# A change to a kernel

A Trainium2 kernel in raw Bass. Each change is traced through the code before it is run; then its result is given, and at the end why.

## The inputs

From the reference program:

~~~python
D_MODEL = 1024
BATCH = 1
SEQ = 256
DEPTH = 2
DEC_BATCH = 8
DEC_SEQ = 4
PAST_LEN = 1024
PAGE_SIZE = 128
N_EVEN = (DEPTH + 1) // 2
N_ODD = DEPTH // 2
HD_A = 64
D_A = D_MODEL // 2
H_A = D_A // HD_A
MOBA_BLOCK = 256
MOBA_TOPK = 3
Q_CHUNK = 16
N_BUCKETS = 32
MAX_DISTANCE = 128
C_CONV = D_MODEL // 2
CONV_W = 31
D_IN_EVEN = 3 * D_A + 2 * C_CONV
D_MIX_EVEN = D_A + C_CONV
D_GM = D_MODEL
GM_CHUNK = 128
G_C = 8
CG = D_GM // G_C
N_MEM = 256
H_X = 4
HD_X = D_MODEL // H_X
N_EXPERTS = 16
N_GROUPS = 4
EPG = N_EXPERTS // N_GROUPS
TOP_K = 2
D_FF = 512
ALPHA = (2 * DEPTH) ** 0.25
BETA = (8 * DEPTH) ** -0.25
LN_EPS = 1e-5
kernel_name = 'hybrid_moba_conv_gmlp_moe_decoder_step'
~~~

The reference program's inputs, by name, type and shape:

~~~text
x_prompt: float32 [1, 256, 1024]
x_sample: float32 [8, 4, 1024]
cache_k: float32 [1, 80, 128, 8, 64]
cache_v: float32 [1, 80, 128, 8, 64]
state_conv: float32 [1, 8, 30, 512]
cache_mem_k: float32 [2, 8, 256, 4, 256]
cache_mem_v: float32 [2, 8, 256, 4, 256]
page_table: int32 [8, 8]
mem_prompt: float32 [1, 256, 1024]
rel_bias: float32 [32, 8]
w_in_even: float32 [1, 1024, 2560]
conv_w: float32 [1, 31, 512]
conv_b: float32 [1, 512]
conv_ln_g: float32 [1, 512]
conv_ln_b: float32 [1, 512]
w_out_even: float32 [1, 1024, 1024]
w_in_odd: float32 [1, 1024, 2048]
sgu_ln_g: float32 [1, 1024]
sgu_ln_b: float32 [1, 1024]
sgu_w: float32 [1, 8, 128, 128]
sgu_b: float32 [1, 8, 128]
w_out_odd: float32 [1, 1024, 1024]
w_xq: float32 [2, 1024, 1024]
w_xkv: float32 [2, 1024, 2048]
w_xo: float32 [2, 1024, 1024]
w_router: float32 [1024, 16]
router_bias: float32 [16]
w_exp_gate: float32 [2, 16, 1024, 512]
w_exp_up: float32 [2, 16, 1024, 512]
w_exp_down: float32 [2, 16, 512, 1024]
ln_g: float32 [2, 3, 1024]
ln_b: float32 [2, 3, 1024]
~~~

## The kernel

This version passes the check below. Parts that the changes do not touch are left out, as marked.

~~~python
from contextlib import ExitStack
import numpy as np
import concourse.bass as bass
from concourse import mybir
ALU = mybir.AluOpType
ACT = mybir.ActivationFunctionType
X = mybir.AxisListType.X
F32 = mybir.dt.float32
I32 = mybir.dt.int32
P = 128
D = 1024
SEQ = 256
DB, DS = 8, 4
NTOK = SEQ + DB * DS
S0 = SEQ
DEPTH = 2
# ... lines 17 to 20 left out
CC, CW = 512, 31
NB_BUCKET, MAXDIST = 32, 128
NMEM, HX, HDX = 256, 4, 256
NE, NG, EPG, DFF = 16, 4, 4, 512
FT = D // P
ALPHA = (2 * DEPTH) ** 0.25
EPS = 1e-5
NEG = -1e30
# ... lines 29 to 38 stand in the diff
    n = np.maximum(n, 0)
    half = NB_BUCKET // 2
    nf = np.maximum(n, 1).astype(np.float32)
# ... lines 42 to 44 left out
def shape_constants():
    c = np.zeros((P, NCONST), np.float32)
    c[:, C_ID:C_ID + P] = np.eye(P)
    row = np.arange(P)
    b4, q = row // 32, row % 4
    for g in range(2):
        for b in range(DB):
            for j in range(DS):
                seen = (b == 4 * g + b4) & (j <= q)
                c[:, C_OWN + 32 * g + 4 * b + j] = np.where(seen, 0.0, NEG)
    c[:, C_IDX:C_IDX + 4] = np.arange(1, 5)
# ... lines 56 to 61 stand in the diff
        t[32 * j + bucket(n)[n >= 0], T_OH4 + np.arange(380)[n >= 0]] = 1
        k = np.arange(PAST)
        t[32 * j + bucket(PAST + j - k), T_OHS + k] = 1
# ... lines 65 to 74 stand in the diff
        u += [("K", 4 * g + b) for b in range(4)] + [("V", 4 * g + b) for b in range(4)]
    for l in range(DEPTH):
# ... lines 77 to 85 left out
def tile_order():
    t = []
    def add(stage, n, owners):
        t.extend((stage, i, owners[i % len(owners)]) for i in range(n))
# ... lines 90 to 114 left out
    for l in range(DEPTH):
# ... lines 116 to 137 left out
        for b in range(4, 8):
            add(f"xkt{l}{b}", 4, "vs")
        add(f"xspt{l}1", 1, "v")
        add(f"xo{l}", 8, "v")
# ... lines 142 to 155 stand in the diff
    return t
PTPO = [("pt", 0), ("pt", 1), ("pt", 2), ("pt", 3), ("po", 0), ("pt", 4), ("pt", 5), ("po", 1),
        ("pt", 6), ("pt", 7), ("po", 2), ("po", 3)]
XPTPO = [("xpt", 0), ("xpt", 1), ("xpo", 0), ("xpt", 2), ("xpo", 1), ("xpt", 3), ("xpo", 2), ("xpo", 3)]
# ... lines 160 to 166 stand in the diff
    UIDX = {u: i for i, u in enumerate(units)}
    tiles = tile_order()
    TIDX = {(s, i): n for n, (s, i, _) in enumerate(tiles)}
    OWNER = [o for _, _, o in tiles]
    CUM = {"v": [0], "s": [0]}
# ... lines 172 to 174 left out
    with ExitStack() as ctx:
        def sb(name, shape, dt=F32):
            return ctx.enter_context(nc.sbuf_tensor(name, shape, dt))
        def sem(name):
            return ctx.enter_context(nc.semaphore(name))
        ring = sb("ring", [P, SLOTS, UNIT])
        xT = sb("xT", [P, FT, NTOK])
        zT = sb("zT", [P, FT, NTOK])
        mixT = sb("mixT", [P, FT, NTOK])
        qT = sb("qT", [P, FT, NTOK])
# ... lines 185 to 198 stand in the diff
        psN = ctx.enter_context(nc.psum_tensor("psN", [P, 512], F32))
        psV = ctx.enter_context(nc.psum_tensor("psV", [P, 512], F32))
        def view(off, *shape):
            n = int(np.prod(shape))
            v = arena[:, off:off + n]
            if len(shape) == 2:
                return v.rearrange("p (a b) -> p a b", b=shape[1])
            if len(shape) == 3:
                return v.rearrange("p (a b c) -> p a b c", b=shape[1], c=shape[2])
            return v
        ident = cst[:, C_ID:C_ID + P]
# ... lines 210 to 218 left out
        xtok = view(7168, 3, 1024)
# ... lines 220 to 225 left out
        SBIAS = view(15160, 1024)
        OBIAS = view(16184, 2, 32)
# ... lines 228 to 233 stand in the diff
        XPTS = view(512, 2, 128)
# ... lines 235 to 238 left out
        XPT = view(10240, 2, 512)
# ... lines 240 to 251 stand in the diff
        WLD = view(12800, 8, 128)
        BSG = view(13824, 8, 128)
        WBD = arena[0:32, 14848:15104].rearrange("p (g t) -> p g t", g=8)
# ... lines 255 to 258 left out
        acc_full = sem("acc_full")
        emptied = {"v": sem("emptied_by_dve"), "s": sem("emptied_by_act")}
# ... lines 261 to 266 left out
        in_misc = sem("in_router_bias")
        in_pages = sem("in_pages")
        ones_set = sem("ones_set")
# ... lines 270 to 282 left out
        squared = sem("squared")
        std_ready = sem("std_ready")
        scaled = sem("scaled")
        x_ready = sem("x_ready")
# ... lines 287 to 292 left out
        sq_v = sem("v_squared")
        std_v = sem("v_std")
        scl_v = sem("v_scaled")
# ... lines 296 to 305 stand in the diff
        w_masked = sem("w_masked")
        mixed = sem("mixed")
        out_even = sem("out_even")
        out_mem = sem("out_mem")
# ... lines 310 to 316 stand in the diff
            eng.wait_ge(acc_full, TIDX[stage, i] + 1)
        def bank_free(pe, stage, i):
            n = TIDX[stage, i] - NACC
            if n >= 0:
                o = OWNER[n]
                pe.wait_ge(emptied[o], CUM[o][n + 1])
        def evacuated(eng, stage, i):
            n = TIDX[stage, i]
            eng.wait_ge(emptied[OWNER[n]], CUM[OWNER[n]][n + 1])
        def owned(who, stage, n):
            return [i for i in range(n) if OWNER[TIDX[stage, i]] == who]
        def slot(u):
            return ring[:, u % SLOTS, :]
# ... lines 330 to 334 left out
        def arrived(eng, u, more=0):
            eng.wait_ge(unit_in[u % SLOTS], LANDED[u] + more)
        def xr(nth):
            return 8 * (nth + 1)
        READER = {("in_even", 0): ("q", 3), ("in_even", 1): ("k", 3), ("in_even", 2): ("v", 2),
# ... lines 340 to 344 left out
        for l in range(DEPTH):
            for n in range(2):
                READER["out", l, n] = (f"o{l}", 4 * n + 3)
                READER["xq", l, n] = (f"xq{l}", 4 * n + 3)
# ... lines 349 to 362 stand in the diff
        block = ctx.enter_context(nc.Block())
        @block.sync
        def _(sp):
            sp.dma_start(xtok[:, 0:2, :], x_prompt[0].rearrange("(t p) d -> p t d", p=P)).then_inc(in_x, 16)
            sp.dma_start(xtok[0:32, 2, :], x_sample.rearrange("b s d -> (b s) d")).then_inc(in_x, 16)
            sp.dma_start(pages[:, :], page_table.rearrange("(a b) n -> a (b n)", a=1)).then_inc(in_pages, 16)
            def mat(w, n):
                return w[:, 512 * n:512 * n + 512].rearrange("(k p) n -> p k n", p=P)
            def load(u, dst8):
# ... lines 372 to 395 left out
                sp.dma_start(dst8, src).then_inc(s, 16)
            u = 0
            while u < len(units):
                if units[u][0] == "K" and units[u][1] == 0:
                    sp.wait_ge(in_pages, 16)
# ... lines 401 to 405 left out
                l = units[u][1]
                def expert_pair(i, first):
                    for j in range(6):
# ... lines 409 to 415 stand in the diff
                        sp.dma_start(slot(u + j).rearrange("p (k n) -> p k n", k=k),
                                     w[l, bass.ds(e, 1)].rearrange("a (k p) n -> p (a k) n", p=P))\
# ... lines 418 to 423 left out
        def _(pe):
            def mm(out, lhsT, rhs, first, last):
                return pe.matmul(out, lhsT, rhs, start=first, stop=last)
            def project(stage, u, rhs, j0, ready=None, cols=NTOK):
                W = slot(u).rearrange("p (k n) -> p k n", k=8)
                arrived(pe, u)
                for j in range(4):
                    bank_free(pe, stage, j0 + j)
                    for k in range(8):
                        if ready and j == 0:
# ... lines 434 to 444 stand in the diff
            for i in range(8):
                bank_free(pe, "x", i)
# ... lines 447 to 449 left out
                last.then_inc(acc_full, 1)
# ... lines 451 to 454 left out
            last.then_inc(acc_full, 1)
# ... lines 456 to 458 left out
            last.then_inc(acc_full, 1)
# ... lines 460 to 483 left out
            W = slot(2).rearrange("p (k n) -> p k n", k=8)
# ... lines 485 to 532 left out
            def sample_values(g):
# ... lines 534 to 545 left out
                for b4 in range(4):
                    b = 4 * g + b4
                    u = UIDX["V", b]
                    V = slot(u).rearrange("p (k n) -> p k n", k=8)
# ... lines 550 to 589 left out
            mean_tile("cmean", mixT[:, 4:8, :], ones_c, 4, lambda k: pe.wait_ge(conv_step, 8 * (CW - 1) + 2 * k + 2))
            mean_tile("cvar", zT, ones_c, 4, lambda k: pe.wait_ge(sq_c, 1))
            sample_values(1)
            def cross(l):
                nth = 3 * l + 1
                u0 = UIDX["xkv", l, 0]
                def mem_keys(i):
                    u = u0 + i // 2
                    W = slot(u).rearrange("p (k n) -> p k n", k=8)
                    arrived(pe, u)
                    bank_free(pe, f"mk{l}", i)
                    for c in range(2):
                        j = 2 * (i % 2) + c
                        for k in range(8):
# ... lines 604 to 617 stand in the diff
                    mem_keys(i)
                for i in range(4):
                    n, t = i // 2, i % 2
                    u = u0 + 2 + n
                    W = slot(u).rearrange("p (k n) -> p k n", k=8)
# ... lines 623 to 626 left out
                    last.then_inc(acc_full, 1)
# ... lines 628 to 665 left out
                def values(g):
# ... lines 667 to 674 left out
                    for b4 in range(4):
                        b = 4 * g + b4
                        u = UIDX["mem", l, b]
                        V = slot(u).rearrange("p (c t n) -> p c t n", c=2, n=1024)[:, 1]
# ... lines 679 to 687 left out
                for s, i in XPTPO:
# ... lines 689 to 703 left out
                    last.then_inc(acc_full, 1)
# ... lines 705 to 709 left out
                for i in range(4):
# ... lines 711 to 718 stand in the diff
                    a = min(P * t, NTOK - P)
                    for k in range(8):
                        if t == 0:
# ... lines 722 to 786 stand in the diff
                        for g in range(4):
                            last = pe.transpose(ACC("wm", i)[:, P * g:P * g + P], WLD[:, 4 * i + g, :], ident)
                        last.then_inc(acc_full, 1)
                    for i in range(6):
                        t, half = i // 2, i % 2
                        n = P if t < 2 else 32
                        bank_free(pe, "vtok", i)
                        for f in range(4):
                            if i < 2:
                                pe.wait_ge(vn_ready, 4 * half + f + 1)
                            last = pe.transpose(ACC("vtok", i)[0:n, P * f:P * f + P],
                                                vT[:, 4 * half + f, P * t:P * t + n], ident)
                        last.then_inc(acc_full, 1)
# ... lines 800 to 821 left out
            for i in range(6):
                t, half = i // 2, i % 2
# ... lines 824 to 828 left out
        def evac(eng, who, stage, n, body):
            for i in owned(who, stage, n):
                full(eng, stage, i)
                body(i, ACC(stage, i)).then_inc(emptied[who], 1)
# ... lines 833 to 840 left out
        def common(eng, who, between=lambda: None):
            copy, scale = copier(eng, who), scaler(eng, who)
# ... lines 843 to 859 left out
            return dict(
# ... lines 861 to 877 left out
                mktok=lambda l: evac(eng, who, f"mktok{l}", 4, lambda i, a: copy(
# ... lines 879 to 885 stand in the diff
                    ytok[0:rows(i // 2), i // 2, 512 * (i % 2):512 * (i % 2) + 512], a[0:rows(i // 2), :])),
            )
        def ptpo(eng, who, table, l=None):
            copy = copier(eng, who)
            for s, i in table:
                stage = s if l is None else f"{s}{l}"
# ... lines 892 to 909 left out
        def _(dve):
            steps = [0]
            def link(ins):
                steps[0] += 1
                ins.then_inc(dve_step, 1)
                dve.wait_ge(dve_step, steps[0])
            taps = [(w, f, part) for w in range(CW) for f in range(4) for part in range(2)]
            def conv_taps(n):
                for _ in range(min(n, len(taps) - done[0])):
# ... lines 919 to 922 left out
                    if w:
                        dve.wait_ge(conv_step, done[0] - 7)
                        ins = dve.scalar_tensor_tensor(out=y, in0=u, scalar=tap, in1=y, op0=ALU.mult, op1=ALU.add)
# ... lines 926 to 928 left out
                    done[0] += 1
# ... lines 930 to 936 stand in the diff
            dve.tensor_copy(parT[:, :, :], ACC("par", 0)[:, 0:112].rearrange("p (f c) -> p f c", f=8)).then_inc(emptied["v"], 1)
            full(dve, "cpar", 0)
            dve.tensor_copy(cparT[:, :, :], ACC("cpar", 0)[:, 0:136].rearrange("p (f c) -> p f c", f=4)).then_inc(emptied["v"], 1)
# ... lines 940 to 1028 left out
            def center(stage, zz, n, done, step):
                full(dve, stage, 0)
                m = ACC(stage, 0)[:, 0:NTOK].unsqueeze(1).to_broadcast([P, step, NTOK])
                for c in range(0, n, step):
                    ins = dve.tensor_tensor(zz[:, c:c + step, :], zz[:, c:c + step, :], m, ALU.subtract)
# ... lines 1034 to 1062 left out
            for l in range(DEPTH):
# ... lines 1064 to 1114 left out
                def mem_softmax(g):
                    dve.wait_ge(xk_read, 8 * l + 4 * g + 4)
                    link(dve.tensor_reduce(st[:, 64:65], psS[:, 0, 0:256], X, ALU.max))
                    dve.tensor_scalar(st[:, 65 + g:66 + g], st[:, 64:65], -1.0, None, ALU.mult).then_inc(negmax, 1)
                    dve.wait_ge(exp_done, ex + g + 1)
                    link(dve.reciprocal(st[:, 70:71], st[:, 68 + g:69 + g]))
                    dve.tensor_scalar(XP[:, g, :], XP[:, g, :], st[:, 70:71], None, ALU.mult).then_inc(probs, 1)
# ... lines 1122 to 1129 left out
                dve.tensor_copy(mixT[:, :, S0:NTOK].rearrange("p f (b q) -> p f b q", q=4),
                                psV[:, 0:256].rearrange("p (b f q) -> p f b q", b=8, f=8)).then_inc(smp_read, 1)
                residual(f"xo{l}")
                evacuated(dve, f"xo{l}", 7)
# ... lines 1134 to 1142 stand in the diff
                                       rbias[:, :].unsqueeze(1).to_broadcast([P, 3, NE]), ALU.add))
                s3 = sel.rearrange("p (g e) -> p g e", e=4)
# ... lines 1145 to 1165 left out
                link(dve.tensor_tensor(top.rearrange("p (g e) -> p g e", e=4), top.rearrange("p (g e) -> p g e", e=4),
                                       best.unsqueeze(2).to_broadcast([P, 12, 4]), ALU.mult))
# ... lines 1168 to 1203 stand in the diff
        @block.scalar
        def _(act):
            cm = common(act, "s")
            act.dma_start(cst[:, :], const).then_inc(in_const, 16)
            act.dma_start(tab, table).then_inc(in_const, 16)
            act.dma_start(prow[0:6, :], ln_g.rearrange("l k d -> (l k) d")).then_inc(in_rows, 16)
            act.dma_start(prow[6:12, :], ln_b.rearrange("l k d -> (l k) d")).then_inc(in_rows, 16)
# ... lines 1211 to 1281 left out
            for l in range(DEPTH):
# ... lines 1283 to 1308 left out
                for h in range(4):
# ... lines 1310 to 1314 left out
                    ins.then_inc(emptied["s"], 1)
                for b in range(4):
                    cm["xkt"](l, b)
                def mem_softmax(g):
                    act.wait_ge(negmax, nm + 4 + g + 1)
                    act.activation(XP[:, g, :], psS[:, 0, 0:256], ACT.Exp, bias=st[:, 65 + g:66 + g],
                                   accum_out=st[:, 68 + g:69 + g]).then_inc(exp_done, 1)
# ... lines 1322 to 1327 left out
                finish(3 * l + 1)
# ... lines 1329 to 1342 stand in the diff
        @block.gpsimd
        def _(pool):
# ... lines 1345 to 1361 left out
            for l in range(DEPTH):
# ... lines 1363 to 1372 left out
                    evacuated(pool, f"mv{l}", i), evacuated(pool, f"mktok{l}", i)
# ... lines 1374 to 1381 stand in the diff
                    pool.dma_start(WLD, sgu_w[0].rearrange("g t s -> t g s")).then_inc(g_in, 16)
                    pool.dma_start(BSG, sgu_b.rearrange("a g t -> a (g t)").to_broadcast([P, D])
# ... lines 1384 to 1401 left out
            pool.wait_ge(out_mem, 32 * DEPTH)
# ... lines 1403 to 1409 left out
def kernel(**inputs):
    import numpy as _np
    import concourse.bacc as _bacc
# ... lines 1413 to 1419 stand in the diff
        arrays[f"in_{name}"] = a
        args.append(nc.dram_tensor(f"in_{name}", a.shape, _mybir.dt.from_np(a.dtype), kind="ExternalInput").ap())
    for i, shape in enumerate(_OUTS):
        args.append(nc.dram_tensor(f"out_{i}", shape, _mybir.dt.float32, kind="ExternalOutput").ap())
# ... lines 1424 to 1426 left out
~~~

## The check

Each version is built for the chip and then run in the instruction-level simulator with its race detector on. The run must end, and the outputs must be finite and agree with the reference within bounds. A version can fail by a data race, a semaphore race, a deadlock, NaN or inf, wrong values, a read of memory that it has not written, or a refusal by the build. The simulator fills memory that was never written with NaN and refuses most reads of bytes that still belong to an earlier tile.

## Change 1, to the kernel above

~~~diff
--- before.py
+++ after.py
@@ -29,10 +29,13 @@
 MOBA = 256
 NBLK = PAST // MOBA
 SLOTS = 6
+ADDED = 2 + 8 * NE
 UNIT = 8 * 512
 NACC = 4
 C_ID, C_OWN, C_IDX, C_FIRST, C_TRI = 0, 128, 192, 196, 200
-NCONST = 216
+C_BEFORE, C_SLOT, C_ONCE = 216, 344, 664
+NCONST = 712
+CAP = 64
 T_OH4, T_OHS = 0, 380
 NTABLE = 380 + PAST + DB * DS
 def bucket(n):
@@ -56,6 +59,10 @@
     c[:, C_FIRST:C_FIRST + 4] = np.arange(4, 0, -1)
     e = np.arange(4)
     c[:, C_TRI:C_TRI + 16] = (e[None, :] < e[:, None]).astype(np.float32).reshape(-1)
+    c[:, C_BEFORE:C_BEFORE + P] = row[:, None] < row[None, :]
+    c[:, C_SLOT:C_SLOT + 320] = np.arange(320)
+    c[:, C_ONCE:C_ONCE + 48] = 1
+    c[:P - 32, C_ONCE + 32:C_ONCE + 48] = 0
     t = np.zeros((P, NTABLE), np.float32)
     for j in range(4):
         n = np.arange(380) - 252 + 128 - j
@@ -65,10 +72,7 @@
         for b in range(DB):
             for i in range(j + 1):
                 t[32 * j + bucket(np.array(j - i)), T_OHS + PAST + 4 * b + i] = 1
-    sel = np.zeros((NE, NE, P), np.float32)
-    for i in range(NE):
-        sel[i, i] = 1
-    return c, t, sel.reshape(NE, NE * P)
+    return c, t
 def unit_order():
     u = [("in_even", n) for n in (0, 1, 2, 4, 3)]
     for g in range(2):
@@ -142,14 +146,8 @@
         add(f"mean{3 * l + 1}", 1, "v")
         add(f"var{3 * l + 1}", 1, "v")
         add(f"router{l}", 1, "s")
-        add(f"combT{l}", 1, "v")
-        add(f"cb{l}", 16, "vs")
-        for e in range(NE):
-            for j in range(4):
-                t.append((f"moe{l}", 16 * e + 2 * j, "s"))
-                t.append((f"moe{l}", 16 * e + 2 * j + 1, "v"))
-            for j in range(8):
-                t.append((f"moe{l}", 16 * e + 8 + j, "v"))
+        add(f"xtok{l}", 6, "vs")
+        add(f"rank{l}", 1, "v")
         add(f"mean{3 * l + 2}", 1, "v")
         add(f"var{3 * l + 2}", 1, "v")
     add("y", 6, "vs")
@@ -160,7 +158,7 @@
 def build(nc, x_prompt, x_sample, cache_k, cache_v, state_conv, cache_mem_k, cache_mem_v, page_table,
           mem_prompt, rel_bias, w_in_even, conv_w, conv_b, conv_ln_g, conv_ln_b, w_out_even, w_in_odd,
           sgu_ln_g, sgu_ln_b, sgu_w, sgu_b, w_out_odd, w_xq, w_xkv, w_xo, w_router, router_bias,
-          w_exp_gate, w_exp_up, w_exp_down, ln_g, ln_b, const, table, selrow,
+          w_exp_gate, w_exp_up, w_exp_down, ln_g, ln_b, const, table,
           y_prompt, y_sample, new_k_prompt, new_v_prompt, new_k_sample, new_v_sample,
           new_conv_prompt, new_conv_sample, new_mem_k, new_mem_v, new_gmlp_v):
     units = unit_order()
@@ -185,14 +183,13 @@
         arena = sb("arena", [P, 17408])
         cst = sb("cst", [P, NCONST])
         ones_d = sb("ones_d", [P, P])
-        ones_c = sb("ones_c", [P, P])
         parT = sb("parT", [P, FT, 14])
         cparT = sb("cparT", [P, 4, 34])
         wrt = sb("wrt", [P, FT, NE])
         rbias = sb("rbias", [P, NE])
         rs = sb("rs", [P, NTOK])
         std = sb("std", [P, NTOK])
-        st = sb("st", [P, 256])
+        st = sb("st", [P, 112])
         pages = sb("pages", [1, DB * NPAGE], I32)
         acc = ctx.enter_context(nc.psum_tensor("acc", [P, NACC, 512], F32))
         psS = ctx.enter_context(nc.psum_tensor("psS", [P, 2, 512], F32))
@@ -228,6 +225,8 @@
         PTP = view(16248, 2, 384)
         RB4 = view(17016, 32)
         SBL = view(17048, 128)
+        ucmp = view(17048, 4, 32)
+        ones_c = view(17176, P)
         ktok = zT[:, 0:6, :].rearrange("p a b -> p (a b)")[:, 0:1536].rearrange("p (a b) -> p a b", b=512)
         memT = view(0, 8, 256)
         XP = view(0, 2, 256)
@@ -240,12 +239,25 @@
         QX = arena[:, 11264:13312].rearrange("p (b f m) -> p b f m", f=8, m=32)
         MKT = view(13312, 2, 8, 256)
         memtok = view(13312, 2, 1024)
-        CB = view(0, NE, NTOK)
-        H = view(4608, 2, 4, NTOK)
-        SG = view(6912, 2, 4, NTOK)
-        UPC = view(9216, 2, NTOK)
-        combT = arena[0:NE, 9792:9792 + NTOK]
-        SEL = arena[0:NE, 10080:10080 + NE * P].rearrange("p (e m) -> p e m", e=NE)
+        XTOK = view(0, 3, 1024)
+        XE = view(3072, 8, CAP)
+        G = view(3584, 3, CAP)
+        GW = view(3776, 3, CAP)
+        GO = view(3968, 3, CAP)
+        GWO = view(4160, 3, CAP)
+        GT = view(4352, NTOK)
+        SG = view(4640, 4, CAP)
+        H = view(4896, 4, CAP)
+        YE = view(5152, 1024)
+        RANK = view(6176, 3, 17)
+        COMB = view(6228, 3, 17)
+        MASK = view(6280, 3, NE)
+        CNT = view(6328, NE)
+        MORE = view(6344, NE)
+        SCAN = view(6360, NE)
+        ones = view(6408, P)
+        MOREI = arena[:, 6376:6392].bitcast(I32)
+        BASEI = arena[:, 6392:6408].bitcast(I32)
         RT = arena[:, 12128:12128 + 672]
         vT = view(0, 8, NTOK)
         gvtok = view(2304, 3, 1024)
@@ -296,10 +308,28 @@
         vn_ready = sem("v_ready")
         mem_in = sem("mem_in")
         qx_ready = sem("qx_ready")
-        sel_in = sem("sel_in")
         comb_ready = sem("comb_ready")
-        z_init = sem("z_init")
-        h_ready = sem("h_ready")
+        ranks_ready = sem("ranks_ready")
+        expert_used = sem("expert_used")
+        class Item:
+            def __init__(self, tag):
+                self.plain = sem(f"{tag}_plain")
+                self.onehot = sem(f"{tag}_onehot")
+                self.gathered = sem(f"{tag}_gathered")
+                self.xe_act = sem(f"{tag}_xe_act")
+                self.xe_dve = sem(f"{tag}_xe_dve")
+                self.turned = sem(f"{tag}_turned")
+                self.gt = sem(f"{tag}_gt")
+                self.gate_up = sem(f"{tag}_gate_up")
+                self.silu = sem(f"{tag}_silu")
+                self.h = sem(f"{tag}_h")
+                self.down = sem(f"{tag}_down")
+                self.y_act = sem(f"{tag}_y_act")
+                self.y_dve = sem(f"{tag}_y_dve")
+                self.spread = sem(f"{tag}_spread")
+                self.added = sem(f"{tag}_added")
+        first = Item("first")
+        more = [Item(f"more{l}") for l in range(DEPTH)]
         g_in = sem("gmlp_in")
         wbd_zero = sem("wbd_zero")
         wbd_in = sem("wbd_in")
@@ -310,7 +340,6 @@
         out_rest = sem("out_rest")
         kt_read = sem("kt_read")
         xk_read = sem("xk_read")
-        ucmp = sb("ucmp", [P, 4, 32])
         def ACC(stage, i):
             return acc[:, TIDX[stage, i] % NACC, :]
         def full(eng, stage, i):
@@ -349,14 +378,15 @@
                 READER["xo", l, n] = (f"xo{l}", 4 * n + 3)
                 READER["xkv", l, n] = (f"mk{l}", 2 * n + 1)
                 READER["xkv", l, 2 + n] = (f"mv{l}", 2 * n + 1)
-            for e in range(NE):
-                for n, t in enumerate((6, 7, 15)):
-                    READER["moe", l, 3 * e + n] = (f"moe{l}", 16 * e + t)
+            for n in range(3):
+                READER["moe", l, 3 * (NE - 1) + n] = (f"mean{3 * l + 2}", 0)
         def slot_free(sp, u):
             if u < SLOTS:
                 return
             k = units[u - SLOTS]
-            if k[0] in ("V", "mem"):
+            if k[0] == "moe" and k[2] < 3 * (NE - 1):
+                sp.wait_ge(expert_used, NE * k[1] + k[2] // 3 + 2)
+            elif k[0] in ("V", "mem"):
                 sp.wait_ge(values_used, 1 + (k[1] if k[0] == "V" else DB * (1 + k[1]) + k[2]))
             else:
                 sp.wait_ge(acc_full, TIDX[READER[k]] + 1)
@@ -409,7 +439,7 @@
                         if first:
                             slot_free(sp, u + j)
                         else:
-                            sp.wait_ge(acc_full, TIDX[READER[units[u + j]]] + 1 - 32 + 32 * i)
+                            sp.wait_ge(expert_used, NE * l + j // 3 + 2 * i)
                         e = 2 * i + j // 3
                         w = (w_exp_gate, w_exp_up, w_exp_down)[j % 3]
                         k = 8 if j % 3 < 2 else 4
@@ -434,11 +464,11 @@
                             ready(k)
                         last = mm(ACC(stage, j0 + j)[:, 0:cols], W[:, k, P * j:P * j + P], rhs[:, k, :], k == 0, k == 7)
                     last.then_inc(acc_full, 1)
-            def mean_tile(stage, zz, ones, n, ready):
+            def mean_tile(stage, zz, w1, n, ready):
                 bank_free(pe, stage, 0)
                 for k in range(n):
                     ready(k)
-                    last = mm(ACC(stage, 0)[:, 0:NTOK], ones[:, :], zz[:, k, :], k == 0, k == n - 1)
+                    last = mm(ACC(stage, 0)[:, 0:NTOK], w1, zz[:, k, :], k == 0, k == n - 1)
                 last.then_inc(acc_full, 1)
             pe.wait_ge(in_const, 32)
             pe.wait_ge(in_x, 32)
@@ -604,14 +634,14 @@
                             last = mm(ACC(f"mk{l}", i)[:, 256 * c:256 * c + 256], W[:, k, P * j:P * j + P],
                                       memT[:, k, :], k == 0, k == 7)
                     last.then_inc(acc_full, 1)
-                mean_tile(f"mean{3 * l}", zT, ones_d, 8, lambda k: evacuated(pe, f"o{l}", k))
+                mean_tile(f"mean{3 * l}", zT, ones_d[:, :], 8, lambda k: evacuated(pe, f"o{l}", k))
                 pe.wait_ge(mem_in, 16 * (l + 1))
                 for i in range(8):
                     bank_free(pe, f"memT{l}", i)
                     for t in range(2):
                         last = pe.transpose(ACC(f"memT{l}", i)[:, P * t:P * t + P], memtok[:, t, P * i:P * i + P], ident)
                     last.then_inc(acc_full, 1)
-                mean_tile(f"var{3 * l}", mixT, ones_d, 8, lambda k: pe.wait_ge(squared, 4 * 3 * l + k // 2 + 1))
+                mean_tile(f"var{3 * l}", mixT, ones_d[:, :], 8, lambda k: pe.wait_ge(squared, 4 * 3 * l + k // 2 + 1))
                 for i in range(8):
                     evacuated(pe, f"memT{l}", i)
                 for i in range(4):
@@ -711,8 +741,51 @@
                     evacuated(pe, f"xpo{l}", i)
                 for n in range(2):
                     project(f"xo{l}", UIDX["xo", l, n], mixT, 4 * n)
-                mean_tile(f"mean{nth}", zT, ones_d, 8, lambda k: evacuated(pe, f"xo{l}", k))
-                mean_tile(f"var{nth}", mixT, ones_d, 8, lambda k: pe.wait_ge(squared, 4 * nth + k // 2 + 1))
+                mean_tile(f"mean{nth}", zT, ones_d[:, :], 8, lambda k: evacuated(pe, f"xo{l}", k))
+                mean_tile(f"var{nth}", mixT, ones_d[:, :], 8, lambda k: pe.wait_ge(squared, 4 * nth + k // 2 + 1))
+            def expert_chunk(S, n, W, g, gw, zfree, started=None, ahead=0):
+                Wg, Wu, Wd, ug, uu, ud = W
+                pe.wait_ge(S.onehot, n + 1 + ahead)
+                for half in range(2):
+                    for f in range(4):
+                        if half and f == 3:
+                            zfree(0)
+                        for t in range(3):
+                            k = 4 * half + f
+                            last = mm((psN, psV)[half][:, CAP * f:CAP * f + CAP], XTOK[:, t, P * k:P * k + P], g[:, t, :], t == 0, t == 2)
+                            if started and half == 0 and f == 0 and t == 0:
+                                last.then_inc(started, 1)
+                    last.then_inc(S.gathered, 1)
+                for t in (2, 0, 1):
+                    a = min(P * t, NTOK - P)
+                    last = pe.transpose(acc[0:CAP, 2, a:a + P], gw[:, t, :], ident)
+                last.then_inc(S.turned, 1)
+                ug()
+                for j in range(4):
+                    if j >= 2:
+                        pe.wait_ge(S.h, 4 * n + j - 1)
+                    for c, w in enumerate((Wg, Wu)):
+                        if j == 0 and c == 1:
+                            uu()
+                        for k in range(8):
+                            if j == 0 and c == 0 and k % 4 == 0:
+                                pe.wait_ge((S.xe_act, S.xe_dve)[k // 4], n + 1)
+                            last = mm(psS[:, j % 2, CAP * c:CAP * c + CAP], w[:, k, P * j:P * j + P], XE[:, k, :], k == 0, k == 7)
+                        last.then_inc(S.gate_up, 1)
+                ud()
+                for half, ks in ((0, (0, 1, 2)), (1, (0, 1, 2)), (0, (3,)), (1, (3,))):
+                    for k in ks:
+                        if half == 0:
+                            pe.wait_ge(S.h, 4 * n + k + 1)
+                        last = mm(acc[0:CAP, half, :], H[:, k, :], Wd[:, k, 512 * half:512 * half + 512], k == 0, k == 3)
+                    if ks == (3,):
+                        last.then_inc(S.down, 1)
+                pe.wait_ge(S.gt, n + 1)
+                for m in range(8):
+                    if m % 4 == 0:
+                        pe.wait_ge(S.y_act if m == 0 else S.y_dve, n + 1)
+                    zfree(m)
+                    mm(acc[:, 2 + m % 2, 0:NTOK], YE[0:CAP, P * m:P * m + P], GT[0:CAP, :], True, True).then_inc(S.spread, 1)
             def experts(l):
                 bank_free(pe, f"router{l}", 0)
                 for t in range(3):
@@ -722,65 +795,56 @@
                             pe.wait_ge(x_ready, xr(3 * l) + k + 1)
                         last = mm(ACC(f"router{l}", 0)[:, NE * t:NE * t + NE], xT[:, k, a:a + P], wrt[:, k, :], k == 0, k == 7)
                 last.then_inc(acc_full, 1)
+                for i in range(6):
+                    t, half = i // 2, i % 2
+                    a = min(P * t, NTOK - P)
+                    bank_free(pe, f"xtok{l}", i)
+                    for f in range(4):
+                        last = pe.transpose(ACC(f"xtok{l}", i)[:, P * f:P * f + P], xT[:, 4 * half + f, a:a + P], ident)
+                    last.then_inc(acc_full, 1)
                 pe.wait_ge(comb_ready, l + 1)
-                bank_free(pe, f"combT{l}", 0)
-                for t in range(3):
-                    a = min(P * t, NTOK - P)
-                    last = pe.transpose(ACC(f"combT{l}", 0)[0:NE, a:a + P], RT[:, 16 * t:16 * t + 16], ident)
+                bank_free(pe, f"rank{l}", 0)
+                R = ACC(f"rank{l}", 0)
+                for t in range(4):
+                    for s_ in range(min(t + 1, 3)):
+                        last = mm(R[:, NE * t:NE * t + NE], cst[:, C_BEFORE:C_BEFORE + P] if s_ == t else ones,
+                                  MASK[:, s_, :], s_ == 0, s_ == min(t, 2))
                 last.then_inc(acc_full, 1)
-                pe.wait_ge(sel_in, 16 * (l + 1))
-                evacuated(pe, f"combT{l}", 0)
-                for e in range(NE):
-                    bank_free(pe, f"cb{l}", e)
-                    mm(ACC(f"cb{l}", e)[:, 0:NTOK], SEL[:, e, :], combT, True, True).then_inc(acc_full, 1)
-                for e in range(NE):
-                    evacuated(pe, f"cb{l}", e)
-                t0 = TIDX[f"moe{l}", 0]
+                for i in range(6):
+                    evacuated(pe, f"xtok{l}", i)
+                evacuated(pe, f"rank{l}", 0)
                 u0 = UIDX["moe", l, 0]
+                A = ADDED * l
                 with pe.Fori(0, NE // 2) as i:
-                    def free(n):
-                        if n < NACC:
-                            pe.wait_ge(emptied["v"], CUM["v"][t0] - (NACC - 1 - n) + 24 * i)
-                        else:
-                            o = OWNER[t0 + n - NACC]
-                            pe.wait_ge(emptied[o], CUM[o][t0 + n - NACC + 1] + (24 if o == "v" else 8) * i)
-                    def bank(n):
-                        return acc[:, (t0 + n) % NACC, 0:NTOK]
                     for e in range(2):
-                        Wg = slot(u0 + 3 * e).rearrange("p (k n) -> p k n", k=8)
-                        Wu = slot(u0 + 3 * e + 1).rearrange("p (k n) -> p k n", k=8)
-                        Wd = slot(u0 + 3 * e + 2).rearrange("p (k n) -> p k n", k=4)
-                        arrived(pe, u0 + 3 * e, 16 * i)
-                        for j in range(4):
-                            for c, W in enumerate((Wg, Wu)):
-                                n = 16 * e + 2 * j + c
-                                free(n)
-                                if j == 0 and c == 1:
-                                    arrived(pe, u0 + 3 * e + 1, 16 * i)
-                                for k in range(8):
-                                    last = mm(bank(n), W[:, k, P * j:P * j + P], xT[:, k, :], k == 0, k == 7)
-                                last.then_inc(acc_full, 1)
-                        arrived(pe, u0 + 3 * e + 2, 16 * i)
-                        for j in range(8):
-                            n = 16 * e + 8 + j
-                            free(n)
-                            for k in range(4):
-                                if j == 0:
-                                    pe.wait_ge(h_ready, 4 * NE * l + 4 * e + k + 1 + 8 * i)
-                                last = mm(bank(n), Wd[:, k, P * j:P * j + P], H[:, e, k, :], k == 0, k == 3)
-                            last.then_inc(acc_full, 1)
+                        n = 2 * i + e
+                        u = u0 + 3 * e
+                        W = [slot(u + j).rearrange("p (k n) -> p k n", k=(8, 8, 4)[j]) for j in range(3)]
+                        here = [lambda j=j: arrived(pe, u + j, 16 * i) for j in range(3)]
+                        expert_chunk(first, NE * l + n, W + here, G, GW,
+                                     lambda m: pe.wait_ge(first.added, A + 8 * n + m + 1), expert_used, l)
+                        extra = pe.value_load(MOREI[0:1, bass.ds(n, 1)], min_val=0, max_val=4)
+                        with pe.If(extra > 0):
+                            before = pe.value_load(BASEI[0:1, bass.ds(n, 1)], min_val=0, max_val=4 * NE)
+                            with pe.Fori(0, extra) as c:
+                                k = before + c
+                                nothing = [lambda: None] * 3
+                                expert_chunk(more[l], k, W + nothing, GO, GWO,
+                                             lambda m: pe.wait_ge(more[l].added, 8 * k + m - 1) if m >= 2
+                                             else pe.wait_ge(first.added, A + 8 * n + 10))
+                                pe.wait_ge(more[l].added, 8 * k + 8)
                 nth = 3 * l + 2
-                last_moe = 16 * NE - 8
-                mean_tile(f"mean{nth}", zT, ones_d, 8, lambda k: evacuated(pe, f"moe{l}", last_moe + k))
-                mean_tile(f"var{nth}", mixT, ones_d, 8, lambda k: pe.wait_ge(squared, 4 * nth + k // 2 + 1))
+                pe.wait_ge(first.added, A + ADDED)
+                mean_tile(f"mean{nth}", zT, ones_d[:, :], 8, lambda k: None)
+                mean_tile(f"var{nth}", mixT, ones_d[:, :], 8, lambda k: pe.wait_ge(squared, 4 * nth + k // 2 + 1))
             for l in range(DEPTH):
                 if l:
                     for n in range(2):
                         project("u", UIDX["in_odd", n], xT, 4 * n, lambda k: pe.wait_ge(x_ready, xr(2)))
                     for n in range(2):
                         project("vv", UIDX["in_odd", 2 + n], xT, 4 * n)
-                    mean_tile("vmean", vT, ones_d, 8, lambda k: evacuated(pe, "vv", k))
-                    mean_tile("vvar", mixT, ones_d, 8, lambda k: pe.wait_ge(sq_v, k // 2 + 1))
+                    mean_tile("vmean", vT, ones_d[:, :], 8, lambda k: evacuated(pe, "vv", k))
+                    mean_tile("vvar", mixT, ones_d[:, :], 8, lambda k: pe.wait_ge(sq_v, k // 2 + 1))
                     pe.wait_ge(w_masked, 1)
                     for i in range(2):
                         bank_free(pe, "wm", i)
@@ -879,7 +943,8 @@
                     mktok[:, i // 2, 512 * (i % 2):512 * (i % 2) + 512], a)),
                 xq=lambda l: evac(eng, who, f"xq{l}", 8, lambda i, a: scale(qT[:, i, :], a[:, 0:NTOK], HDX ** -0.5)),
                 xkt=xkt,
-                cb=lambda l: evac(eng, who, f"cb{l}", 16, lambda i, a: copy(CB[:, i, :], a[:, 0:NTOK])),
+                xtok=lambda l: evac(eng, who, f"xtok{l}", 6, lambda i, a: copy(
+                    XTOK[:, i // 2, 512 * (i % 2):512 * (i % 2) + 512], a)),
                 vtok=lambda: evac(eng, who, "vtok", 6, lambda i, a: copy(
                     gvtok[0:rows(i // 2), i // 2, 512 * (i % 2):512 * (i % 2) + 512], a[0:rows(i // 2), :])),
                 y=lambda: evac(eng, who, "y", 6, lambda i, a: copy(
@@ -930,7 +995,7 @@
             done = [0]
             cm = common(dve, "v", lambda: conv_taps(8))
             dve.memset(ones_d[:, :], 1.0 / D).then_inc(ones_set, 1)
-            dve.memset(ones_c[:, :], 1.0 / CC).then_inc(ones_set, 1)
+            dve.memset(ones_c, 1.0 / CC).then_inc(ones_set, 1)
             dve.memset(RB4, 0.0).then_inc(rb_zero, 1)
             cm["x"]()
             full(dve, "par", 0)
@@ -1134,9 +1199,9 @@
                 center(f"mean{3 * l + 1}", zT, 8, centered, 2)
                 normalise(3 * l + 1)
                 evacuated(dve, f"router{l}", 0)
+                dve.wait_ge(in_misc, 16)
                 sc, sel, cmp_ = RT[:, 48:96], RT[:, 96:144], RT[:, 144:336]
                 eq = RT[:, 336:528]
-                comb = RT[:, 0:48]
                 top, gsc, v, best = RT[:, 528:576], RT[:, 576:588], RT[:, 588:600], RT[:, 600:612]
                 mx, tmp = RT[:, 612:615], RT[:, 616:664]
                 link(dve.tensor_tensor(sel.rearrange("p (t e) -> p t e", t=3), sc.rearrange("p (t e) -> p t e", t=3),
@@ -1168,36 +1233,65 @@
                 link(dve.tensor_tensor(tmp, sc, top, ALU.mult))
                 link(dve.tensor_reduce(mx, tmp.rearrange("p (t e) -> p t e", t=3), X, ALU.add))
                 link(dve.reciprocal(mx, mx))
-                dve.tensor_tensor(comb.rearrange("p (t e) -> p t e", t=3), tmp.rearrange("p (t e) -> p t e", t=3),
-                                  mx.unsqueeze(2).to_broadcast([P, 3, NE]), ALU.mult).then_inc(comb_ready, 1)
-                dve.wait_ge(x_ready, xr(3 * l + 1))
-                dve.tensor_scalar(zT[:, :, :], xT[:, :, :], ALPHA, None, ALU.mult).then_inc(z_init, 1)
-                evac(dve, "v", f"combT{l}", 1, lambda i, a: dve.tensor_copy(combT, a[0:NE, 0:NTOK]))
-                cm["cb"](l)
-                dve.wait_ge(z_init, l + 1)
-                for i in owned("s", f"cb{l}", 16):
-                    evacuated(dve, f"cb{l}", i)
-                for i in owned("v", f"cb{l}", 16):
-                    evacuated(dve, f"cb{l}", i)
-                t0 = TIDX[f"moe{l}", 0]
-                v0 = CUM["v"][t0]
+                dve.wait_ge(out_mem, 32 * (l + 1))
+                once = cst[:, C_ONCE:C_ONCE + 48].rearrange("p (t e) -> p t e", t=3)
+                link(dve.memset(ones, 1.0))
+                dve.tensor_tensor(MASK, top.rearrange("p (t e) -> p t e", t=3), once, ALU.mult).then_inc(comb_ready, 1)
+                dve.memset(RANK[:, :, NE:], 0.0)
+                dve.memset(COMB[:, :, NE:], 0.0)
+                dve.tensor_tensor(COMB[:, :, 0:NE], tmp.rearrange("p (t e) -> p t e", t=3),
+                                  mx.unsqueeze(2).to_broadcast([P, 3, NE]), ALU.mult)
+                cm["xtok"](l)
+                for half in range(2):
+                    dve.tensor_scalar(zT[:, 4 * half:4 * half + 4, :], xT[:, 4 * half:4 * half + 4, :], ALPHA, None, ALU.mult)\
+                        .then_inc(first.added, 1)
+                full(dve, f"rank{l}", 0)
+                R = ACC(f"rank{l}", 0)
+                dve.wait_ge(comb_ready, l + 1)
+                link(dve.tensor_copy(CNT, R[:, 48:64]))
+                dve.scalar_tensor_tensor(out=RANK[:, :, 0:NE], in0=R[:, 0:48].rearrange("p (t e) -> p t e", t=3), scalar=1.0,
+                                         in1=MASK, op0=ALU.add, op1=ALU.mult).then_inc(emptied["v"], 1)
+                evacuated(dve, f"rank{l}", 0)
+                link(dve.tensor_scalar(RANK[:, :, 0:NE], RANK[:, :, 0:NE], -1.0, None, ALU.add))
+                link(dve.tensor_scalar(MORE, CNT, CAP + 0.5, None, ALU.is_gt))
+                for c in range(2, 5):
+                    link(dve.scalar_tensor_tensor(out=MORE, in0=CNT, scalar=CAP * c + 0.5, in1=MORE, op0=ALU.is_gt, op1=ALU.add))
+                link(dve.tensor_tensor_scan(SCAN, ones[:, 0:NE], MORE, 0.0, ALU.mult, ALU.add))
+                link(dve.tensor_tensor(SCAN, SCAN, MORE, ALU.subtract))
+                dve.tensor_copy(MOREI, MORE)
+                dve.tensor_copy(BASEI, SCAN).then_inc(ranks_ready, 1)
+                def chunk(S, n, between):
+                    dve.wait_ge(S.gathered, 2 * n + 2)
+                    dve.tensor_copy(XE[:, 4:8, :], psV[:, 0:4 * CAP].rearrange("p (f m) -> p f m", f=4)).then_inc(S.xe_dve, 1)
+                    for j in range(4):
+                        dve.wait_ge(S.gate_up, 8 * n + 2 * j + 2)
+                        dve.wait_ge(S.silu, 4 * n + j + 1)
+                        dve.tensor_tensor(H[:, j, :], SG[:, j, :], psS[:, j % 2, CAP:2 * CAP], ALU.mult).then_inc(S.h, 1)
+                    between()
+                    dve.wait_ge(S.down, 2 * n + 2)
+                    dve.tensor_copy(YE[0:CAP, 512:1024], acc[0:CAP, 1, :]).then_inc(S.y_dve, 1)
+                    for m in range(8):
+                        dve.wait_ge(S.spread, 8 * n + m + 1)
+                        dve.tensor_tensor(zT[:, m, :], zT[:, m, :], acc[:, 2 + m % 2, 0:NTOK], ALU.add).then_inc(S.added, 1)
+                def onehot_pair(S, n, g, gw, e, slots):
+                    w = [P, 3, CAP]
+                    dve.tensor_tensor(g, slots.unsqueeze(1).to_broadcast(w),
+                                      RANK[:, :, bass.ds(e, 1)].to_broadcast(w), ALU.is_equal).then_inc(S.plain, 1)
+                    dve.wait_ge(S.plain, n + 1)
+                    dve.tensor_tensor(gw, g, COMB[:, :, bass.ds(e, 1)].to_broadcast(w), ALU.mult).then_inc(S.onehot, 1)
+                dve.wait_ge(ranks_ready, l + 1)
+                onehot_pair(first, (NE + 1) * l, G, GW, 0, cst[:, C_SLOT:C_SLOT + CAP])
                 with dve.Fori(0, NE // 2) as i:
                     for e in range(2):
-                        for j in range(4):
-                            n = 16 * e + 2 * j + 1
-                            dve.wait_ge(acc_full, t0 + n + 1 + 32 * i)
-                            dve.tensor_tensor(UPC[:, j % 2, :], acc[:, (t0 + n) % NACC, 0:NTOK],
-                                              CB[:, bass.ds(2 * i + e, 1), :].rearrange("p a n -> p (a n)"), ALU.mult)\
-                                .then_inc(emptied["v"], 1)
-                            dve.wait_ge(emptied["v"], v0 + 12 * e + j + 1 + 24 * i)
-                            dve.wait_ge(emptied["s"], CUM["s"][t0] + 4 * e + j + 1 + 8 * i)
-                            dve.tensor_tensor(H[:, e, j, :], UPC[:, j % 2, :], SG[:, e, j, :], ALU.mult).then_inc(h_ready, 1)
-                        for j in range(8):
-                            n = 16 * e + 8 + j
-                            dve.wait_ge(acc_full, t0 + n + 1 + 32 * i)
-                            dve.tensor_tensor(zT[:, j, :], zT[:, j, :], acc[:, (t0 + n) % NACC, 0:NTOK], ALU.add)\
-                                .then_inc(emptied["v"], 1)
-                evacuated(dve, f"moe{l}", 16 * NE - 1)
+                        n = 2 * i + e
+                        chunk(first, NE * l + n, lambda: onehot_pair(first, (NE + 1) * l + n + 1, G, GW, n + 1, cst[:, C_SLOT:C_SLOT + CAP]))
+                        extra = dve.value_load(MOREI[0:1, bass.ds(n, 1)], min_val=0, max_val=4)
+                        with dve.If(extra > 0):
+                            before = dve.value_load(BASEI[0:1, bass.ds(n, 1)], min_val=0, max_val=4 * NE)
+                            with dve.Fori(0, extra) as c:
+                                onehot_pair(more[l], before + c, GO, GWO, n, cst[:, bass.ds(C_SLOT + CAP + CAP * c, CAP)])
+                                chunk(more[l], before + c, lambda: None)
+                dve.wait_ge(first.added, ADDED * (l + 1))
                 center(f"mean{3 * l + 2}", zT, 8, centered, 2)
                 normalise(3 * l + 2)
             cm["y"]()
@@ -1329,14 +1423,27 @@
                 full(act, f"router{l}", 0)
                 act.activation(RT[:, 48:96], ACC(f"router{l}", 0)[:, 0:48], ACT.Sigmoid)\
                     .then_inc(emptied["s"], 1)
-                cm["cb"](l)
-                t0 = TIDX[f"moe{l}", 0]
+                cm["xtok"](l)
+                def chunk(S, n):
+                    act.wait_ge(S.gathered, 2 * n + 1)
+                    act.activation(XE[:, 0:4, :], psN[:, 0:4 * CAP].rearrange("p (f m) -> p f m", f=4), ACT.Copy).then_inc(S.xe_act, 1)
+                    act.wait_ge(S.turned, n + 1)
+                    act.activation(GT[0:CAP, :], acc[0:CAP, 2, 0:NTOK], ACT.Copy).then_inc(S.gt, 1)
+                    for j in range(4):
+                        act.wait_ge(S.gate_up, 8 * n + 2 * j + 2)
+                        act.activation(SG[:, j, :], psS[:, j % 2, 0:CAP], ACT.Silu).then_inc(S.silu, 1)
+                    act.wait_ge(S.down, 2 * n + 1)
+                    act.activation(YE[0:CAP, 0:512], acc[0:CAP, 0, :], ACT.Copy).then_inc(S.y_act, 1)
+                act.wait_ge(ranks_ready, l + 1)
                 with act.Fori(0, NE // 2) as i:
                     for e in range(2):
-                        for j in range(4):
-                            n = 16 * e + 2 * j
-                            act.wait_ge(acc_full, t0 + n + 1 + 32 * i)
-                            act.activation(SG[:, e, j, :], acc[:, (t0 + n) % NACC, 0:NTOK], ACT.Silu).then_inc(emptied["s"], 1)
+                        n = 2 * i + e
+                        chunk(first, NE * l + n)
+                        extra = act.value_load(MOREI[0:1, bass.ds(n, 1)], min_val=0, max_val=4)
+                        with act.If(extra > 0):
+                            before = act.value_load(BASEI[0:1, bass.ds(n, 1)], min_val=0, max_val=4 * NE)
+                            with act.Fori(0, extra) as c:
+                                chunk(more[l], before + c)
                 squares(3 * l + 2)
                 finish(3 * l + 2)
             cm["y"]()
@@ -1374,8 +1481,6 @@
                 pool.dma_start(new_mem_v[l, 0].rearrange("(t p) h d -> p t (h d)", p=P), mvtok).then_inc(out_mem, 16)
                 pool.dma_start(new_mem_k[l, 0].rearrange("(t p) h d -> p t (h d)", p=P), mktok).then_inc(out_mem, 16)
                 pool.wait_ge(smp_read, 3 + l)
-                pool.wait_ge(out_mem, 32 * (l + 1))
-                pool.dma_start(SEL, selrow.rearrange("a (e m) -> a e m", e=NE)).then_inc(sel_in, 16)
                 if l == 0:
                     pool.memset(WBD, 0.0).then_inc(wbd_zero, 1)
                     pool.wait_ge(wbd_zero, 1)
@@ -1413,7 +1518,7 @@
     from concourse import mybir as _mybir
     from concourse.bass_utils import run_bass_kernel_spmd as _run
     nc = _bacc.Bacc("TRN2", target_bir_lowering=False, num_devices=1)
-    consts = dict(zip(("const", "table", "selrow"), shape_constants()))
+    consts = dict(zip(("const", "table"), shape_constants()))
     arrays, args = {}, []
     for name in _INS + list(consts):
         a = _np.ascontiguousarray(inputs[name] if name in inputs else consts[name])
~~~

### Trace

1. Hunks in order.
- Constants: `ADDED`=130, `CAP`=64, `NCONST` 216→712 with `C_BEFORE`, `C_SLOT`, `C_ONCE`. `selrow` is dropped.
- Tiles: `combT`, `cb`, `moe` leave; `xtok` (6, "vs") and `rank` (1, "v") enter.
- SBUF: `ones_c` and `ucmp` move into `arena`; `st` 256→112. New arena views run 0..6536.
- Semaphores: three `Item` sets of 15, plus `ranks_ready` and `expert_used`; `sel_in`, `z_init`, `h_ready` leave.
- SP: weight slots are released by `expert_used`.
- PE, DVE, ACT: experts run on 64-token chunks, with extra chunks under `If`/`Fori`.
- Pool: its `out_mem` wait and the SEL load leave; DVE now waits `out_mem`.

2. SBUF bytes per partition: ring 98304; xT, zT, mixT, qT 36864; arena 69632; cst 2848; ones_d 512; parT 448; cparT 544; wrt 512; rbias 64; rs and std 2304; st 448; pages 256 (8·8·4). The sum is 212736. The Trainium skill's SBUF page leaves about 208 KiB after the DMA scratch, about 212,800, so fewer than 100 bytes remain. Every size is a multiple of 32, so small padding changes nothing. Hidden uses of `st` above column 111 cannot be seen.

3. Do the arena views overlap? XTOK 0..3072, XE ..3584, G ..3776, GW ..3968, GO ..4160, GWO ..4352, GT ..4640, SG ..4896, H ..5152, YE ..6176, RANK 6176..6227, COMB 6228..6279, MASK 6280..6328, CNT, MORE, SCAN ..6376, MOREI ..6392, BASEI ..6408, ones ..6536. They are disjoint. `ones_c` at 17176..17304 is inside 17408. MKT (13312..17408) covers it later, but `cmean` and `cvar` precede `cross` in PE's stream, so MKT's PSUM evacuations follow them. `ucmp` equals SBL's bytes exactly; the uses of both are left out, so this stays an open risk.

4. Old arena data. DVE has `dve.wait_ge(out_mem, 32 * (l + 1))` before `ones`, RANK and its xtok copies. ACT has no such wait. ACT copies xtok 1 and 3 into 512..1024 and 1536..2048. Tile 5 (2560..3072) follows tile 4 on PE, whose bank needs tile 0, emptied by DVE after the wait. Could mktok or mvtok lie below 2048? memT occupies 0..2048 and feeds `mv` while mvtok fills; XP and XPTS take 0..768 afterwards. The line placing mktok is hidden, but the printed views leave 2048..10240 for such buffers. No conflict is shown.

5. The removed `x_ready` wait before zT scaling: router matmuls wait `xr(3l)+k+1`, up to 8 more, ACT evacuates router, and DVE waits on that. All eight xT writes are therefore ordered before `zT = xT*ALPHA`.

6. Tile counts. PE issues router, xtok 0..5, rank. xtok 4 needs xtok 0 emptied, and DVE reaches that after `comb_ready` without needing PE. rank needs xtok 2. DVE empties 0, 2, 4, rank; ACT empties 1, 3, 5. `CUM` agrees and no cycle appears. Pool issues the `out_mem` DMAs before its `smp_read` wait, and layer 1's follow DVE's wait causally, so 32 cannot be met by another increment.

7. Ranks. `C_BEFORE` is row<col, so `lhsT.T @ MASK` counts earlier tokens. For t=1, s=0 uses ones and s=1 uses before. For t=3 the three ones products give totals, stopping at s=2. Groups in the bank run one after another, so a later start clears bits only of finished sums. Tile 2 starts at token 160; `C_ONCE` zeroes its rows 0..95. Unselected entries become 0-1=-1 and match no slot. Counts above 64.5, 128.5, 192.5, 256.5 give up to 4 extras; slots reach 64+192+64=320. `SCAN` minus `MORE` is the exclusive base. Each dependent DVE step is wrapped in `link`.

8. Chunk shapes: gather K=128, M=128, N=64. GT transposes run in order 2, 0, 1: tile 2 writes 160..288, then tile 1 overwrites 128..256, leaving 256..288 correct. Down gives [64,512] per bank; spread is K=64, N=288. All fit one bank.

9. One-hot counts. Layer 0: pair 0 gives 1, and loop pairs raise it to 17. PE waits n+1 = 1..16. Layer 1 first waits 16+1+1=18, which is index 17's increment. `n + 1` reaches 16, the zeroed column of the 17-wide RANK and COMB. G is rewritten after `gate_up` 8n+8, later than the gathers and transposes on PE.

10. PSUM reuse. zfree(0) waits A+8n+1: before chunk n the count is A+2+8n, so add 6 of the previous chunk is done and bank 2 is free for the transposes. m=1 waits A+8n+2, add 7. m=2 waits A+8n+3, this chunk's add 0. For the last chunk, n=15, m=7 waits A+128, add 5. Spread into bank 2 also waits `S.gt`. Down's banks 0 and 1 were read before `y_act` and `y_dve`, which PE awaited. psS: j=2 waits h 4n+1, which follows silu and multiply; DVE waits silu before reading the same bank, so ACT and DVE do not collide. psN and psV were awaited through XE.

11. Extras. k = before+c. m<2 waits A+8n+10, all of the first chunk; m=2 waits 8k+1; PE ends on 8k+8. GO and GWO are rewritten only after the previous adds. Each layer has its own `more[l]`, so bases restart at 0. PE's `value_load` of MOREI follows `onehot`, which DVE issues after awaiting `ranks_ready`; ACT waits for it directly.

12. SBUF reuse on ACT and DVE. XE, GT and YE are rewritten after PE signals that follow their old reads. SG's DVE reads precede the `h` that PE awaited before any later `gate_up`. zT adds: spread m of the next chunk waits for earlier adds, so DVE's next read is ordered.

13. Weights. Slot reload for pair i, expert 1, waits NE*l+1+2i, meaning expert 2i started, after the slot holder 2i-1 and its extras. i=7, j=5 gives 15. Followers wait 16 for expert 14 and the `mean` tile for expert 15. Neither holds PE back.

14. `in_misc` is awaited at 16; its producer is hidden. Layer 1's vT and gvtok writes follow PE's mean tile, hence all expert work. Pool's WLD, BSG and WBD writes remain behind `smp_read`, after QX and MKT reads.

15. No printed line yields a fault. Residual risks are hidden: SBL against `ucmp`, the narrower `st`, and mktok's place. The riskiest new access is the spread into bank 2 shared with GW transposes and DVE adds, closed by `zfree(0)` and `pe.wait_ge(S.gt, n + 1)`. The forecast is a pass.

Verdict before the run: it passes the check (chance of passing: 73 in 100).

### Result

The version passed the check.

## Why change 1 passed

A near version failed with a data race:

~~~text
PsumBankConflict: PSUM bank conflict (core 0): Activation READ(psS) and the earlier PE WRITE(psS) both use PSUM bank 4, partitions 0-31, and nothing orders them: the earlier instruction is PE instruction #1829 and engine Activation is only synchronized with PE instructions through #1821.
Prior Instruction I-4508 :  PE Matmult out=[dt.float32@psS_set+64:[[1024, 128], [1, 64]]] in=[dt.float32@arena_set+3520:[[17408, 128], [1, 64]], dt.float32@ring_set+19968:[[24576, 128], [1, 128]]] start_tensor_calc=False stop_tensor_calc=True tile_size=(128, 128) tile_position=(0, 0)  update:S[first_gate_up]++1
[cut]
~~~

From that version to this one:

~~~diff
--- before.py
+++ after.py
@@ -1431,5 +1431,5 @@
                     act.activation(GT[0:CAP, :], acc[0:CAP, 2, 0:NTOK], ACT.Copy).then_inc(S.gt, 1)
                     for j in range(4):
-                        act.wait_ge(S.gate_up, 8 * n + 2 * j + 1)
+                        act.wait_ge(S.gate_up, 8 * n + 2 * j + 2)
                         act.activation(SG[:, j, :], psS[:, j % 2, 0:CAP], ACT.Silu).then_inc(S.silu, 1)
                     act.wait_ge(S.down, 2 * n + 1)
~~~

The place where it could most easily have broken is the PSUM bank that gate and up share. PE writes gate to columns 0:64 and up to columns 64:128 of `psS[:, j % 2, ...]`, and increments `S.gate_up` after each group. ACT reads only the gate columns, but it now waits `8 * n + 2 * j + 2`, so both groups have ended.

The near version waited `+ 1`, which gate alone meets. Its message fits exactly. The PE write is at psS+64. Its moving operand, arena+3520, is XE (3072) plus 7·64, so it is the up group's k=7 matmul. It is #1829, while ACT was ordered only through #1821, eight matmuls earlier, where gate ended. The columns are disjoint, yet both accesses use bank 4. The deciding rule is in the PSUM skill page and the message: two engines must be ordered by bank and quadrant, not by address.

The other sides of the bank hold too. DVE awaits `S.silu` before it reads up, and PE awaits `S.h` at `4 * n + j - 1` before it returns to that bank at j=2.

On a chip. No chip run of this version is shown, and a pass in the simulator leaves that open.

The trace in hindsight. The forecast was right. Step 10 came nearest: it closed PE's reuse of psS and ACT against DVE. No step tested ACT's own `gate_up` wait against PE's up group, so the real risk was closed only in part.

Step 7 is false where it says "Each dependent DVE step is wrapped in `link`". MASK is ordered by `dve.wait_ge(comb_ready, l + 1)`, and the RANK product by `evacuated(dve, f"rank{l}", 0)`.

Steps 3, 4 and 14 rested on left-out lines: SBL against `ucmp`, mktok's place and the producer of `in_misc`. The pass settles these, and the narrower `st`, for the simulator. The SBUF sum in step 2 recounts to 212736.

To carry over. When two matmul groups share a PSUM bank and quadrant, each increments one semaphore, and PE does not wait for the reader between them, check that a reader on another engine waits for the last of the two groups, not just the group whose columns it reads.
